# A change to a kernel

A Trainium2 kernel in Tile. Each change is traced through the code before it is run; then its result is given, and at the end why.

## The inputs

From the reference program:

~~~python
D_MODEL = 1024
BATCH = 1
SEQ = 512
DEPTH = 4
CTX_LEN = 256
GRID_W = 64
N_MIXERS = 3
N_CONV_LAYERS = (DEPTH + 2) // N_MIXERS
N_RWKV_LAYERS = (DEPTH + 1) // N_MIXERS
N_ATTN_LAYERS = DEPTH // N_MIXERS
CONV_WIDTH = 31
RWKV_HEAD = 64
RWKV_HEADS = D_MODEL // RWKV_HEAD
DECAY_LORA = 64
ICLR_LORA = 64
ATTN_HEAD = 128
ATTN_Q_HEADS = D_MODEL // 64
ATTN_KV_HEADS = ATTN_Q_HEADS // 2
ATTN_GROUP = ATTN_Q_HEADS // ATTN_KV_HEADS
ATTN_QW = ATTN_Q_HEADS * ATTN_HEAD
ATTN_KVW = ATTN_KV_HEADS * ATTN_HEAD
Q_BLOCK = 128
ROPE_THETA = 10000.0
AXIS_DIM = ATTN_HEAD // 2
NORM_EPS = 1e-6
LN_EPS = 1e-5
GN_EPS = 64e-5
kernel_name = "hybrid_conv_rwkv7_gqa_prefix_dit"
~~~

The reference program's inputs, by name, type and shape:

~~~text
x: float32 [1, 512, 1024]
c: float32 [1, 1024]
ctx: float32 [1, 256, 1024]
c_ctx: float32 [1024]
norm_g: float32 [4, 1024]
mod_w: float32 [4, 1024, 3072]
mod_b: float32 [4, 3072]
conv_w_in: float32 [2, 1024, 3072]
conv_dw: float32 [2, 31, 1024]
conv_db: float32 [2, 1024]
conv_ln_g: float32 [2, 1024]
conv_ln_b: float32 [2, 1024]
conv_w_out: float32 [2, 1024, 1024]
rwkv_mu: float32 [1, 6, 1024]
rwkv_w_r: float32 [1, 1024, 1024]
rwkv_w_k: float32 [1, 1024, 1024]
rwkv_w_v: float32 [1, 1024, 1024]
rwkv_w_g: float32 [1, 1024, 1024]
rwkv_w0: float32 [1, 2, 1024]
rwkv_w1: float32 [1, 2, 1024, 64]
rwkv_w2: float32 [1, 2, 64, 1024]
rwkv_a0: float32 [1, 2, 1024]
rwkv_a1: float32 [1, 2, 1024, 64]
rwkv_a2: float32 [1, 2, 64, 1024]
rwkv_k_k: float32 [1, 1024]
rwkv_k_a: float32 [1, 1024]
rwkv_r_k: float32 [1, 16, 64]
rwkv_ln_g: float32 [1, 1024]
rwkv_ln_b: float32 [1, 1024]
rwkv_w_o: float32 [1, 1024, 1024]
attn_w_in: float32 [1, 1024, 6144]
attn_q_g: float32 [1, 128]
attn_k_g: float32 [1, 128]
attn_w_out: float32 [1, 2048, 1024]
final_g: float32 [1024]
~~~

## The kernel

This version passes the check below. Parts that the changes do not touch are left out, as marked.

~~~python
from contextlib import ExitStack
import numpy as np
import concourse.bass as bass
import concourse.tile as tile
from concourse import mybir
F32 = mybir.dt.float32
F32R = mybir.dt.float32r
AF = mybir.ActivationFunctionType
ALU = mybir.AluOpType
AX = mybir.AxisListType
PSUM = bass.MemoryType.PSUM
DRAM = bass.MemoryType.DRAM
D = 1024
P = 128
NT = D // P
CTX = 256
SEQ = 512
TOK = CTX + SEQ
CW = 31
PAD = CW // 2
DEPTH = 4
C_ID, C_ONE, C_BLK, C_TRI, C_MASK, C_END = 0, 128, 256, 384, 512, 640
def shape_constants():
# ... lines 24 to 30 left out
    c[:, C_MASK:C_MASK + P] = np.tile(m, (2, 1))
# ... lines 32 to 41 left out
class Trunk:
    def __init__(self, tc, I, out, upto=DEPTH, dumps=None):
        self.tc, self.nc, self.I, self.out = tc, tc.nc, I, out
        self.upto, self.dumps = upto, dumps or {}
    marks = None
    def mark(self, label):
        if self.marks is not None:
            self.marks.append((int(self.nc.get_next_instruction_name()[2:]), label))
    def vec(self, name, n=1):
        b = self.vbase[name]
        return self.VT[:, b:b + NT * n]
    def load_vectors(self, ctx):
        nc, tc, I = self.nc, self.tc, self.I
        rows = []
        def add(name, ap, n):
            rows.append((name, ap, n * NT))
# ... lines 58 to 74 left out
        self.VT = self.cp.tile([P, nt * P], F32, name="VT")
        self.vbase = {}
        with tc.tile_pool(name="vr", bufs=1) as vp, tc.tile_pool(name="vps", bufs=2, space=PSUM) as vps:
            VR = vp.tile([P, nt, P], F32, name="VR")
# ... lines 79 to 89 left out
            for t in range(nt):
                ps = vps.tile([P, P], F32, name="vps")
                nc.tensor.transpose(ps, VR[:, t, :], self.ident)
                nc.vector.tensor_copy(self.VT[:, t * P:(t + 1) * P], ps)
    def wload(self, src, kt, cols, lo_eng):
        nc = self.nc
        n = kt * cols
        raw = self.wp.tile([P, 1024], F32, tag="wraw", name="wraw")
        nc.sync.dma_start(raw[:, :n].rearrange("p (k c) -> p k c", c=cols),
                          src.rearrange("(k p) c -> p k c", p=P))
        hi = self.wp.tile([P, 1024], F32R, tag="whi", name="whi")
        nc.scalar.activation(hi[:, :n], raw[:, :n], AF.Copy)
        lo = self.wp.tile([P, 1024], F32R, tag="wlo", name="wlo")
        lo_eng.tensor_tensor(out=lo[:, :n], in0=raw[:, :n], in1=hi.bitcast(F32)[:, :n], op=ALU.subtract)
        return (hi[:, :n].rearrange("p (k c) -> p k c", c=cols),
                lo[:, :n].rearrange("p (k c) -> p k c", c=cols))
    def mm3(self, segs, w, x, kt, m0=0, m=P, k0=0, first=True, last=True):
        nc = self.nc
        (wh, wl), (xh, xl) = w, x
        for k in range(kt):
            for i, (a, b) in enumerate(((wh, xh), (wh, xl), (wl, xh))):
                for ps, ts in segs:
                    nc.tensor.matmul(ps, a[:, k, m0:m0 + m], b[k0 + k][:, ts],
                                     start=first and k == 0 and i == 0,
                                     stop=last and k == kt - 1 and i == 2)
    def modulation(self, i):
# ... lines 116 to 118 left out
        for n in range(6):
            ps = self.ps_s.tile([P, 512], F32, tag="sm", name="mps")
            for h in range(2):
                raw = self.mp.tile([P, 4, 512], F32, tag="mraw", name="mraw")
# ... lines 123 to 128 left out
            row = self.mp.tile([2, 512], F32, tag="mrow", name="mrow")
            nc.vector.tensor_copy(row, ps[0:2, :])
            pt = self.ps_s.tile([P, 512], F32, tag="sm", name="mpt")
# ... lines 132 to 142 left out
    def shift_c(self, i, m, s):
        return self.modT[i][:, m, s:s + 1]
    def gate_c(self, i, m, s):
        return self.modT[i][:, 16 + m, s:s + 1]
    def stat_begin(self, lat_only=False):
        self.stat_ps = self.ps_b.tile([P, 1024], F32, tag="big", name="stat")
        self.stat_segs = [(0, CTX, SEQ)] if lat_only else [(0, CTX, SEQ), (512, 0, CTX)]
    def stat_add(self, m):
        nc = self.nc
        sq = self.tp.tile([P, TOK], F32, tag="sq", name="sq")
        for o, t0, n in self.stat_segs:
            nc.scalar.activation(sq[:, t0:t0 + n], self.xs(m, o // 512), AF.Square)
            nc.tensor.matmul(self.stat_ps[:, o:o + n], self.mean_m, sq[:, t0:t0 + n],
                             start=(m == 0), stop=(m == NT - 1))
    def stat_end(self):
        nc = self.nc
        self.rpool = ExitStack()
        rp = self.rpool.enter_context(self.tc.tile_pool(name="rp", bufs=1, side="right"))
        self.R = R = rp.tile([P, TOK], F32, tag="R", name="R", bufs=1)
        for o, t0, n in self.stat_segs:
            nc.scalar.activation(R[:, t0:t0 + n], self.stat_ps[:, o:o + n], AF.Sqrt, bias=self.eps_n)
            nc.vector.reciprocal(R[:, t0:t0 + n], R[:, t0:t0 + n])
    def segs_of(self, lat_only):
        return [(0, CTX, SEQ)] if lat_only else [(0, CTX, SEQ), (1, 0, CTX)]
    def normed(self, i, R, lat_only):
        nc = self.nc
        out = []
        for m in range(NT):
            hh, hl = self.hhi[:, m, :], self.hlo[:, m, :]
            t = self.tp.tile([P, TOK], F32, tag="t", name="t")
# ... lines 173 to 179 left out
    def conv_layer(self, i, j, lat_only, filler):
        nc, tc, I = self.nc, self.tc, self.I
# ... lines 182 to 195 left out
        with tc.tile_pool(name="cv", bufs=1) as cv, tc.tile_pool(name="cd", bufs=1, space=DRAM) as cd:
            SGD = [cd.tile([P, TOK], F32, name=f"SGD{m}", tag=f"SGD{m}") for m in range(NT)]
            Y = [cv.tile([P, nout], F32, name=f"Y{m}", tag=f"Y{m}") for m in range(NT)]
            hx = self.hx
            for m in range(NT):
                pss = []
                for part in (1, 0, 2):
                    w = self.wload(w_in[:, part * D + m * P: part * D + (m + 1) * P], NT, P, nc.gpsimd)
                    ps = self.ps_b.tile([P, 1024], F32, tag="big", name="cps")
# ... lines 205 to 208 left out
                th = cv.tile([P, 1024], F32, tag="th", name="th")
                nn = 512 + (0 if lat_only else CTX)
                nc.scalar.activation(th[:, :nn], pb[:, :nn], AF.Tanh, scale=0.5)
                yp = cv.tile([P, width], F32, tag="yp", name="yp", bufs=2)
# ... lines 213 to 219 left out
                sg = cv.tile([P, TOK], F32, tag="sg", name="sg", bufs=2)
# ... lines 221 to 227 left out
                a2 = cv.tile([P, nout], F32, tag="a2", name="a2")
                for q in range(npool):
# ... lines 230 to 233 left out
                    else:
                        a3 = cv.tile([P, nout], F32, tag="a3", name="a3")
# ... lines 236 to 245 left out
            pm = self.ps_b.tile([P, 1024], F32, tag="big", name="pm")
            pq = self.ps_b.tile([P, 1024], F32, tag="big", name="pq")
            for m in range(NT):
                sq = self.tp.tile([P, 783], F32, tag="sq", name="sqy")
# ... lines 250 to 258 left out
            mean = cv.tile([P, TOK], F32, tag="a2", name="mean")
            rs = cv.tile([P, TOK], F32, tag="a3", name="rs")
            m2 = self.tp.tile([P, TOK], F32, tag="t", name="m2")
# ... lines 262 to 266 left out
            for m in range(NT):
                z = self.tp.tile([P, TOK], F32, tag="t", name="z")
                sg = cv.tile([P, TOK], F32, tag="sg", name="sg2", bufs=2)
# ... lines 270 to 281 left out
    def out_proj(self, i, w_out, y, segs):
# ... lines 283 to 285 left out
        for m in range(NT):
            w = self.wload(w_out[:, m * P:(m + 1) * P], NT, P, nc.gpsimd)
            ps = self.ps_b.tile([P, 1024], F32, tag="big", name="ops")
# ... lines 289 to 297 left out
    def rwkv_layer(self, i, dr):
        nc, tc, I = self.nc, self.tc, self.I
        keep = lambda n: [dr.tile([P, TOK], F32, name=f"{n}{m}", tag=f"{n}{m}") for m in range(NT)]
        self.dv, self.dbv, self.dg, self.dy = (keep(n) for n in ("dv", "dbv", "dg", "dy"))
        self.dF = [dr.tile([P, 6, TOK], F32, name=f"dF{m}", tag=f"dF{m}") for m in range(NT)]
        self.dvar = dr.tile([2 * NT, TOK], F32, name="dvar", tag="dvar")
# ... lines 304 to 307 left out
        with tc.tile_pool(name="rk", bufs=1) as rk:
            self.T = [rk.tile([P, TOK], F32, name=f"T{d}", tag=f"T{d}") for d in range(2)]
# ... lines 310 to 314 left out
            self.MS = rk.tile([P, 4, NT], F32, name="MS")
# ... lines 316 to 321 left out
            self.KB = rk.tile([P, 2, NT], F32, name="KB")
            nc.vector.tensor_scalar(out=self.KB[:, 0, :], in0=ka, scalar1=-1.0, scalar2=2.0, op0=ALU.mult, op1=ALU.add)
            nc.vector.tensor_scalar(out=self.KB[:, 1, :], in0=ka, scalar1=0.5, scalar2=None, op0=ALU.mult)
            self.a0h = rk.tile([P, 2 * NT], F32, name="a0h")
# ... lines 326 to 336 left out
        with ExitStack() as c3:
            self.open_pools(c3)
            hp = c3.enter_context(tc.tile_pool(name="yp", bufs=1))
            yh = hp.tile([P, NT, TOK], F32R, name="yh")
            yl = hp.tile([P, NT, TOK], F32R, name="yl")
            rs = hp.tile([2 * NT, TOK], F32, name="rs")
# ... lines 343 to 346 left out
            sel = hp.tile([2 * NT, NT, P], F32, name="sel")
            nc.vector.tensor_copy(sel.rearrange("r m (a c) -> r (m a) c", c=64),
                                  self.ident[0:2 * NT, 0:2 * NT].unsqueeze(2).to_broadcast([2 * NT, 2 * NT, 64]))
            for m in range(NT):
                y = self.tp.tile([P, TOK], F32, tag="t", name="yt")
                nc.sync.dma_start(y, self.dy[m])
                g = self.tp.tile([P, 2, TOK], F32, tag="yg", name="yg")
                nc.sync.dma_start(g[:, 0, :], self.dbv[m])
                nc.sync.dma_start(g[:, 1, :], self.dg[m])
                pr = self.ps_b.tile([P, 1024], F32, tag="big", name="pr")
# ... lines 357 to 366 left out
    def rwkv_features(self, i, c1):
        nc, tc, I = self.nc, self.tc, self.I
        hp = c1.enter_context(tc.tile_pool(name="h1", bufs=1))
        self.mark("L1norm")
        W, MB = TOK + 3, 10
        H = [hp.tile([P, W], F32, name=f"H{m}", tag=f"H{m}") for m in range(NT)]
        XX = [hp.tile([P, W - 2], F32, name=f"XX{m}", tag=f"XX{m}") for m in range(NT)]
        segs = [(0, CTX + 1, CTX, SEQ), (1, 0, 0, CTX)]
        for m in range(NT):
# ... lines 376 to 382 left out
            t = self.tp.tile([P, 783], F32, tag="sq", name="nb")
# ... lines 384 to 389 left out
        fp = c1.enter_context(tc.tile_pool(name="f1", bufs=1))
        mu = self.vec("mu", 6)
        class Mix:
            def __init__(mx, n):
                mx.n, mx.h, mx.l = n, [], []
            def step(mx):
# ... lines 396 to 398 left out
                t = self.tp.tile([P, 783], F32, tag="mt", name="mt")
# ... lines 400 to 402 left out
                h = fp.tile([P, W - 2], F32R, tag="mh", name="mh", bufs=MB)
                nc.scalar.activation(h, t, AF.Copy)
                l = fp.tile([P, W - 2], F32R, tag="ml", name="ml", bufs=MB)
# ... lines 406 to 408 left out
            def all(mx):
                for _ in range(NT):
                    mx.step()
                return mx.h, mx.l
        self.mark("L1lora")
        def project(w, x):
            ps = self.ps_b.tile([P, 1024], F32, tag="big", name="pps")
            self.mm3([(ps[:, 0:CTX], slice(0, CTX)), (ps[:, 512:1024], slice(CTX + 1, CTX + 1 + SEQ))], w, x, NT)
            return ps
        psegs = [(0, 0, CTX), (512, CTX, SEQ)]
        def evac(dst, ps, f):
            for o, t0, n in psegs:
                f(dst[:, t0:t0 + n], ps[:, o:o + n], t0, n)
        def lora(x, name):
            wr = self.wp.tile([P, 1024], F32, tag="wraw", name="lraw")
            wv = wr.rearrange("p (k c) -> p k c", c=P)
            for d in range(2):
                nc.sync.dma_start(wv[:, :, 64 * d:64 * d + 64], I[name][0][d].rearrange("(k p) c -> p k c", p=P))
            hi = self.wp.tile([P, 1024], F32R, tag="whi", name="lhi")
            nc.scalar.activation(hi, wr, AF.Copy)
            lo = self.wp.tile([P, 1024], F32R, tag="wlo", name="llo")
            nc.vector.tensor_tensor(out=lo, in0=wr, in1=hi.bitcast(F32), op=ALU.subtract)
            return (hi.rearrange("p (k c) -> p k c", c=P), lo.rearrange("p (k c) -> p k c", c=P)), x
        def wcol(name, m):
            return self.wload(I[name][0][:, m * P:(m + 1) * P], NT, P, nc.vector)
# ... lines 434 to 447 left out
        HA, HB = slice(0, 64), slice(64, 128)
        m1, m4, mk, mv, mr, mg = (Mix(n) for n in (1, 4, 2, 3, 0, 5))
        A2 = fp.tile([P, D], F32, name="A2")
        nc.sync.dma_start(A2, I["rwkv_a2"][0].rearrange("d l c -> (d l) c"))
        AL = fp.tile([P, TOK], F32, name="AL")
# ... lines 453 to 465 left out
        def k_body(m, ps):
            k = self.tp.tile([P, TOK], F32, tag="t", name="k")
            evac(k, ps, lambda d, p, t0, n: nc.scalar.activation(d, p, AF.Copy))
            for n, h in ((1, HA), (0, HB)):
                nc.sync.dma_start(self.dF[m][h, n, :], k[h])
            kp = fp.tile([P, TOK], F32, tag="f0", name="kp", bufs=2)
            nc.gpsimd.tensor_scalar(out=kp, in0=k, scalar1=self.vec("k_k")[:, m:m + 1], scalar2=0.0, op0=ALU.mult, op1=ALU.add)
            sq = self.tp.tile([P, TOK], F32, tag="sq", name="ksq")
            nc.scalar.activation(sq, kp, AF.Square)
            return kp, sq
        def k_post(m, st):
            kp, sq = st
            pn = self.ps_b.tile([P, 1024], F32, tag="big", name="pn")
            rn = fp.tile([P, TOK], F32, tag="f1", name="rn")
            for o, t0, n in psegs:
                nc.tensor.matmul(pn[:, o:o + n], self.blk, sq[:, t0:t0 + n], start=True, stop=True)
                nc.scalar.activation(rn[:, t0:t0 + n], pn[:, o:o + n], AF.Sqrt, bias=self.eps_k)
            nc.vector.reciprocal(rn, rn)
            nc.gpsimd.tensor_tensor(out=kp, in0=kp, in1=rn, op=ALU.mult)
            for n, h in ((0, HA), (1, HB), (2, slice(0, P))):
                nc.sync.dma_start(self.dF[m][h, n, :], kp[h])
        last = phase("L1k", "rwkv_w_k", mk, mv, k_body, k_post, ahead)
        ahead = [wcol("rwkv_w_v", 0), wcol("rwkv_w_v", 1)]
        def v_body(m, ps):
            v = self.tp.tile([P, TOK], F32, tag="t", name="v")
            evac(v, ps, lambda d, p, t0, n: nc.scalar.activation(d, p, AF.Copy))
            nc.sync.dma_start(self.dv[m], v)
            if m == 0:
                last()
        def none(m, st):
            pass
        phase("L1v", "rwkv_w_v", mv, mr, v_body, none, ahead)
        ahead = [wcol("rwkv_w_r", 0), wcol("rwkv_w_r", 1)]
        def r_body(m, ps):
            r = self.tp.tile([P, TOK], F32, tag="t", name="r")
# ... lines 501 to 503 left out
            for d in range(2):
                pa = self.ps_b.tile([P, 1024], F32, tag="big", name="pa")
                w = slice(64 * d, 64 * d + 64)
                t = fp.tile([P, TOK], F32, tag=f"f{d}", name=f"ta{d}", bufs=2 - d)
# ... lines 508 to 513 left out
            k = self.tp.tile([P, TOK], F32, tag="mt2", name="kl")
            for n, h in ((1, HA), (0, HB)):
                nc.sync.dma_start(k[h], self.dF[m][h, n, :])
            q = self.tp.tile([P, TOK], F32, tag="sq", name="q")
            nc.vector.scalar_tensor_tensor(out=q, in0=k, scalar=self.vec("r_k")[:, m:m + 1], in1=r, op0=ALU.mult, op1=ALU.mult)
            u = fp.tile([P, TOK], F32, tag="f2", name="u")
# ... lines 520 to 524 left out
        def r_post(m, q):
            pb = self.ps_b.tile([P, 1024], F32, tag="big", name="pb")
            v = self.tp.tile([P, TOK], F32, tag="mt2", name="vl")
            nc.sync.dma_start(v, self.dv[m])
            bv = fp.tile([P, TOK], F32, tag="f3", name="bv")
            for o, t0, n in psegs:
                nc.tensor.matmul(pb[:, o:o + n], self.blk, q[:, t0:t0 + n], start=True, stop=True)
                nc.vector.tensor_tensor(out=bv[:, t0:t0 + n], in0=pb[:, o:o + n], in1=v[:, t0:t0 + n], op=ALU.mult)
            nc.sync.dma_start(self.dbv[m], bv)
        last2 = phase("L1r", "rwkv_w_r", mr, mg, r_body, r_post, ahead)
        ahead = [wcol("rwkv_w_g", 0), wcol("rwkv_w_g", 1)]
        def g_body(m, ps):
            g = self.tp.tile([P, TOK], F32, tag="t", name="g")
            evac(g, ps, lambda d, p, t0, n: nc.scalar.activation(d, p, AF.Silu))
            nc.sync.dma_start(self.dg[m], g)
            if m == 0:
                last2()
        phase("L1g", "rwkv_w_g", mg, None, g_body, none, ahead)
    def rwkv_scan(self, c2):
        nc, tc = self.nc, self.tc
        C = 64
        HF = 384
        NQ = 6
        EH = -float(np.exp(-0.5))
        tr = c2.enter_context(tc.tile_pool(name="tr", bufs=1))
        sc = c2.enter_context(tc.tile_pool(name="scn", bufs=2))
        ds = c2.enter_context(tc.tile_pool(name="dsc", bufs=2, space=DRAM))
        ps = c2.enter_context(tc.tile_pool(name="pscan", bufs=1, space=PSUM))
        ident = self.ident
        A, B = slice(0, 64), slice(64, 128)
        self.mark("L1scan")
        RW = [sc.tile([P, P], F32, name=f"RW{d}{e}", tag=f"RW{d}{e}", bufs=1) for d in range(2) for e in range(2)]
# ... lines 557 to 560 left out
        ARP = sc.tile([P, NQ, 2 * P], F32, name="ARP", tag="ARP", bufs=1)
        nc.gpsimd.memset(ARP[A, :, P:], 0.0)
        nc.gpsimd.memset(ARP[B, :, 0:P], 0.0)
        V = [sc.tile([P, HF + 2 * C], F32, name=f"V{d}", tag=f"V{d}", bufs=1) for d in range(2)]
# ... lines 565 to 567 left out
        blk2 = sc.tile([P, 2], F32, name="blk2", tag="blk2", bufs=1)
        nc.vector.tensor_copy(blk2, self.blk64[:, ::C])
        def pieces(h, d):
            if d == 0:
                return [(0, h * HF, HF)]
            return [(0, CTX + HF, HF - CTX), (HF - CTX, 0, CTX)] if h == 0 else [(0, CTX, HF)]
        def sm(name, tag="sm", bufs=3):
            return ps.tile([P, 512], F32, tag=tag, name=name, bufs=bufs)
        def aux(name):
            return sm(name, "aux", 1)
        ch = lambda a: a.rearrange("p (q t) -> p q t", t=C)
        def feats(p, h, d, G):
            F = tr.tile([P, 5, HF], F32, tag="F", name="F")
# ... lines 581 to 596 left out
            sg = tr.tile([P, HF], F32, tag="sg", name="sg")
# ... lines 598 to 604 left out
            def slot(s):
                M = tr.tile([P, HF], F32, tag="M", name="M")
                nc.gpsimd.tensor_scalar(out=M, in0=F[:, 4, :], scalar1=self.MS[:, 2 * s + 1, p:p + 1],
                                        scalar2=self.MS[:, 2 * s, p:p + 1], op0=ALU.mult, op1=ALU.add)
                nc.gpsimd.tensor_tensor(out=F[:, s, :], in0=F[:, s, :], in1=M, op=ALU.mult)
            slot(0)
            yield
            Dt = tr.tile([P, NQ, C + 1], F32, tag="Dt", name="Dt")
            iD = tr.tile([P, HF], F32, tag="sg", name="iD")
# ... lines 614 to 618 left out
            G["A", h, d] = Ah = sc.tile([P, NQ, C], F32, tag="A", name="A", bufs=2)
            nc.gpsimd.tensor_tensor(out=Ah, in0=ch(fv[2]), in1=Dt[:, :, 0:C], op=ALU.mult)
            DC = sc.tile([P, NQ], F32, tag="DC", name="DC", bufs=11)
            nc.vector.tensor_copy(DC.unsqueeze(2), Dt[:, :, C:])
            yield
            R = sc.tile([P, NQ, C], F32, tag="R", name="R", bufs=11)
# ... lines 625 to 629 left out
            BK = tr.tile([P, NQ, 2, C], F32, tag="BK", name="BK")
# ... lines 631 to 634 left out
        def grams(p, h, d, G):
            BK = G["BK", h, d]
            GM = sc.tile([P, NQ, 2 * P], F32, tag="GM", name="GM", bufs=10)
            G["GM", h, d] = GM
            pg = {}
            def gram(u):
                if u % 2 == 0:
                    pg[u] = sm("pg").rearrange("p (e c) -> p e c", c=2 * P)
                nc.tensor.matmul(pg[u - u % 2][:, u % 2, :], BK[:, u].rearrange("p s t -> p (s t)"), ARP[:, u, :], start=True, stop=True)
            def mask(u):
                nc.vector.tensor_tensor(out=GM[:, u:u + 2, :].rearrange("p e (a c) -> p (e a) c", c=P),
                                        in0=pg[u].rearrange("p e (a c) -> p (e a) c", c=P),
                                        in1=self.mask.unsqueeze(1).to_broadcast([P, 4, P]), op=ALU.mult)
# ... lines 648 to 655 left out
            yield
            mask(2)
            gram(4)
            yield
            gram(5)
            yield
            BKT = sc.tile([P, NQ, P], F32, tag="BKT", name="BKT", bufs=10)
            G["BKT", h, d] = BKT
            pt = {}
            def turn(u):
                pt[u] = sm("pt").rearrange("p (e c) -> p e c", c=P)
                for e in range(3):
                    nc.tensor.transpose(pt[u][:, e, :], BK[:, u + e].rearrange("p s t -> p (s t)"), ident)
            mask(4)
            u0 = (h * 2 + d) * NQ
            for hd, rows in ((0, A), (1, B)):
                r0, c0 = hd * C, hd * P
                nc.sync.dma_start(G["gw"][hd, u0:u0 + NQ].rearrange("u s t -> s u t"), GM[r0:r0 + 32, :, c0:c0 + C])
                nc.sync.dma_start(G["gn"][hd, u0:u0 + NQ].rearrange("u s t -> s u t"), GM[r0 + 32:r0 + C, :, c0 + 32:c0 + C])
                nc.sync.dma_start(GM[rows, :, c0:c0 + C], G["A", h, d][rows])
            turn(0)
            yield
            nc.scalar.activation(BKT[:, 0:3, :], pt[0][:, 0:3], AF.Copy)
            turn(3)
            yield
            nc.scalar.activation(BKT[:, 3:6, :], pt[3][:, 0:3], AF.Copy)
            yield
        def values(p, h, G):
            VT = sc.tile([P, 2, NQ, P], F32, tag="VT", name="VT", bufs=3)
            G["VT", h] = VT
            pend = None
            for d in range(2):
                if d == 0:
                    dst = V[d][:, C:C + HF]
                else:
                    Vr = tr.tile([P, HF], F32, tag="Vr", name="Vr")
                    dst = Vr
                for o, t0, w in pieces(h, d):
                    nc.sync.dma_start(dst[:, o:o + w], self.dv[p][:, t0:t0 + w])
            yield
            for d in range(2):
                for w0, n in ((0, 4), (4, 3)):
                    pt = aux("pv").rearrange("p (e c) -> p e c", c=P)
                    for e in range(n):
                        w = w0 + e
                        nc.tensor.transpose(pt[:, e, :], V[d][:, w * C:(w + 2) * C], ident)
                    yield
                    na = min(n, NQ - w0)
                    nc.vector.tensor_copy(VT[B, d, w0:w0 + na, 0:C], pt[B, 0:na, 0:C])
                    b0 = 1 if w0 == 0 else 0
                    nc.scalar.activation(VT[A, d, w0 + b0 - 1:w0 + n - 1, C:2 * C], pt[A, b0:n, C:2 * C], AF.Copy)
                    if d == 0 and w0 == 0:
                        nc.scalar.activation(V[1][:, C:C + HF], Vr[:, ::-1], AF.Copy)
                    yield
        def load_inverse(G):
            G["inst"] = inst = tr.tile([P, 32, 32], F32, tag="inst", name="inst")
            for hd in range(2):
                nc.sync.dma_start(inst[hd * 48:hd * 48 + 24], G["gw"][hd][:, :, 0:32])
                nc.sync.dma_start(inst[hd * 48 + 24:hd * 48 + 48], G["gn"][hd])
        def inverse(p, G):
            inst = G["inst"]
            Ti = tr.tile([P, 32, 32], F32, tag="Ti", name="Ti")
            nc.gpsimd.memset(Ti[0:96], 0.0)
            nc.gpsimd.memset(Ti[0:96].rearrange("p a b -> p (a b)")[:, ::33], 1.0)
            Tt = sc.tile([P, 24, C], F32, tag="Tt", name="Tt")
            G["Tt"] = Tt
            for hb in (1, 3):
                nc.gpsimd.memset(Tt[hb * 32:(hb + 1) * 32, :, 0:32], 0.0)
            yield
            for j in range(31):
                n, c = 31 - j, j + 1
                tm = tr.tile([P, 256], F32, tag="tm", name="tm")
                o = tm[0:96, 0:n * c].rearrange("p (a b) -> p a b", b=c)
                nc.vector.tensor_tensor(out=o, in0=inst[0:96, j, j + 1:32].unsqueeze(2).to_broadcast([96, n, c]),
                                        in1=Ti[0:96, j, 0:c].unsqueeze(1).to_broadcast([96, n, c]), op=ALU.mult)
                yield
                nc.vector.tensor_tensor(out=Ti[0:96, j + 1:32, 0:c], in0=Ti[0:96, j + 1:32, 0:c], in1=o, op=ALU.add)
                yield
            nc.vector.tensor_copy(inst[0:96], Ti[0:96].rearrange("p a b -> p b a"))
            td = ds.tile([4, 24, 32, 32], F32, tag="td", name="td")
            ttd = ds.tile([4, 24, 32, 32], F32, tag="ttd", name="ttd")
            nc.sync.dma_start(td.rearrange("a u s t -> (a u) s t"), Ti[0:96])
            nc.sync.dma_start(ttd.rearrange("a u s t -> (a u) s t"), inst[0:96])
            TP = tr.tile([P, 24, 32], F32, tag="TP", name="TP")
            for hb in range(4):
                rows = slice(hb * 32, (hb + 1) * 32)
                if hb % 2 == 0:
                    nc.sync.dma_start(TP[rows], td[hb].rearrange("u s t -> s u t"))
                c0 = (hb % 2) * 32
                nc.sync.dma_start(Tt[rows, :, c0:c0 + 32], ttd[hb].rearrange("u s t -> s u t"))
            G["TP"] = TP
            LO = inst.rearrange("p a b -> p (a b)")[:, 0:24 * 32].rearrange("p (u t) -> p u t", t=32)
            for hd in range(2):
                nc.sync.dma_start(LO[hd * C:hd * C + 32], G["gw"][hd][:, :, 32:C].rearrange("u s t -> s u t"))
            G["LO"] = LO
            yield
        def inverse64(p, G):
            X = TP = G["TP"]
            Tt, LO = G["Tt"], G["LO"]
            px = {}
            def left(g):
                px[g] = aux("px")
                for u in range(12):
                    if u == 6:
                        yield
                    for r0 in (0, 64):
                        nc.tensor.matmul(px[g][r0 + 32:r0 + 64, u * 32:(u + 1) * 32],
                                         LO[r0:r0 + 32, g * 12 + u, :], TP[r0:r0 + 32, g * 12 + u, :],
                                         start=True, stop=True)
            def keep(g):
                for r0 in (32, 96):
                    r = slice(r0, r0 + 32)
                    nc.vector.tensor_copy(X[r, g * 12:g * 12 + 12, :], px[g][r, 0:384].rearrange("p (u c) -> p u c", c=32))
            def right(g):
                for u in range(12):
                    if u == 6:
                        yield
                    for r0 in (0, 64):
                        nc.tensor.matmul(px[g][r0:r0 + 32, u * 32:(u + 1) * 32], X[r0 + 32:r0 + 64, g * 12 + u, :],
                                         Tt[r0 + 32:r0 + 64, g * 12 + u, 32:64], start=True, stop=True)
            def store(g):
                for r0 in (0, 64):
                    r = slice(r0, r0 + 32)
                    nc.scalar.activation(Tt[r, g * 12:g * 12 + 12, 32:64], px[g][r, 0:384].rearrange("p (u c) -> p u c", c=32), AF.Copy)
            for g in range(2):
                yield from left(g)
                yield
                keep(g)
                yield
                yield from right(g)
                yield
                store(g)
                yield
        def scan(p, d, G):
            if d == 0:
                G["O"] = sc.tile([P, TOK], F32, tag="O", name="O")
            O, Tt = G["O"], G["Tt"]
            for i in range(12):
                h, q = divmod(i, NQ)
                VT, GM, R, BKT = (G["VT", h], *(G[n, h, d] for n in ("GM", "R", "BKT")))
                dc = G["DC", h, d][:, q:q + 1]
                hc = lambda hd: slice(hd * C, (hd + 1) * C)
                pc = ps.tile([P, 3, C], F32, tag=f"c{d}", name=f"c{d}")
                pO = ps.tile([P, C], F32, tag=f"o{d}", name=f"o{d}")
# ... lines 800 to 806 left out
                Z = sc.tile([P, C], F32, tag=f"Z{d}", name="Z", bufs=1)
                nc.scalar.activation(Z, pc[:, 0, :], AF.Copy)
                if 0 < i < 11:
                    SD = sc.tile([P, C], F32, tag=f"SD{d}", name="SD", bufs=1)
# ... lines 811 to 827 left out
                if i < 11:
                    h2, q2 = divmod(i + 1, NQ)
                    for hd, own in ((0, A), (1, B)):
                        S = G["VT", h2][own, d, q2, hc(hd)]
# ... lines 832 to 843 left out
        def centre(p, G):
            O = G["O"]
            n = CTX
            pm, sq = {}, {}
            os = [O[:, t * n:(t + 1) * n] for t in range(3)]
            def mean(t):
                pm[t] = aux("gm")
                nc.tensor.matmul(pm[t][:, :n], self.blk64, os[t], start=True, stop=True)
            def take(t):
                nc.vector.tensor_tensor(out=os[t], in0=os[t], in1=pm[t][:, :n], op=ALU.subtract)
            def square(t):
                sq[t] = tr.tile([P, n], F32, tag="osq", name="osq")
                nc.scalar.activation(sq[t], os[t], AF.Square)
            def var(t):
                pm[t] = aux("gv")
                nc.tensor.matmul(pm[t][0:2, :n], blk2, sq[t], start=True, stop=True)
            def keep(t):
                vr = tr.tile([2, n], F32, tag="vr", name="vr")
                nc.scalar.activation(vr, pm[t][0:2, :n], AF.Copy)
                nc.sync.dma_start(self.dvar[2 * p:2 * p + 2, t * n:(t + 1) * n], vr)
            for unit in ((mean, 0), (take, 0), (mean, 1), (take, 1, square, 0), (), (var, 0), (keep, 0, square, 1), (mean, 2),
                         (take, 2), (var, 1), (keep, 1, square, 2), (), (var, 2), (keep, 2)):
                for f, t in zip(unit[::2], unit[1::2]):
                    f(t)
                yield
            nc.sync.dma_start(self.dy[p], O)
            yield
        def named(g, label):
            while True:
                self.mark(label)
                try:
                    v = next(g)
                except StopIteration:
                    return
                yield v
        GS = [{} for _ in range(NT)]
        for p in range(NT):
            GS[p]["gw"] = ds.tile([2, 24, 32, C], F32, tag="gw", name="gw", bufs=3)
            GS[p]["gn"] = ds.tile([2, 24, 32, 32], F32, tag="gn", name="gn", bufs=3)
        quarters = [(p, h, d) for p in range(NT) for h in range(2) for d in range(2)]
        empty = lambda: iter(())
        fg = [named(feats(*q, GS[q[0]]), f"feats{n}") for n, q in enumerate(quarters)]
        gg = [named(grams(*q, GS[q[0]]), f"grams{n}") for n, q in enumerate(quarters)]
        FEATS = {1: 0, 3: 1, 5: 2, 7: 3, 9: 4, 10: 5, 12: 6, 16: 7, 17: 8}
        GRAMS = (2, 4, 6, 8, 10, 12, 13, 14, 15)
        def stream():
            if fg:
                next(fg[0])
            for n in range(-1, len(quarters)):
                for s in range(18):
                    if s == 17:
                        if n + 2 < len(quarters):
                            next(fg[n + 2])
                    else:
                        if s in GRAMS and n >= 0:
                            next(gg[n])
                        if s in FEATS and n + 1 < len(quarters):
                            next(fg[n + 1])
                    yield
        def side(p):
            nxt = 0 <= p + 1 < NT
            G = GS[p + 1] if nxt else None
            early, late = {}, {}
            def run(g, slots, plan):
                for s in slots:
                    plan.setdefault(s, []).append(lambda g=g: next(g, None))
            if nxt:
                iv = named(inverse(p + 1, G), f"inverse{p + 1}")
                late.setdefault(0, []).append(lambda: load_inverse(G))
                run(iv, [3], late)
                for k in range(62):
                    h = 8 + (k * 86) // 62
                    run(iv, [h // 2], early if h % 2 == 0 else late)
                run(iv, [52], late)
                run(named(values(p + 1, 0, G), f"values{p + 1}"), [0] + list(range(24, 32)), late)
                run(named(values(p + 1, 1, G), f"values{p + 1}"), [38] + list(range(46, 54)), late)
                run(named(inverse64(p + 1, G), f"inverse64{p + 1}"), range(60, 72), late)
            if 1 <= p < NT:
                run(named(centre(p - 1, GS[p - 1]), f"centre{p - 1}"), range(8, 24), late)
            for s in range(72):
                for plan in (early, late):
                    for f in plan.get(s, ()):
                        f()
                    yield
        LAG = 6
        with tc.manual_schedule(engines={nc.tensor.engine, nc.vector.engine, nc.scalar.engine, nc.gpsimd.engine}):
            X = stream()
            for _ in range(5 * 18):
                next(X)
            chain = {p: [named(scan(p, d, GS[p]), f"scan{p}") for d in range(2)] for p in range(NT)}
            for p in range(-1, NT + 1):
                Y = side(p)
                for s in range(72 if p < NT else LAG):
                    c = chain.get(p if s >= LAG else p - 1)
                    if c:
                        next(c[s % 2])
                    next(Y)
                    if c:
                        next(c[s % 2])
                    next(X, None)
                    next(Y)
            for _ in named(centre(NT - 1, GS[NT - 1]), f"centre{NT - 1}"):
                pass
    def open_x(self):
        self.xpool = ExitStack()
        self.xcpool = ExitStack()
        xp = self.xpool.enter_context(self.tc.tile_pool(name="xp", bufs=1, side="right"))
        self.xl = [xp.tile([P, SEQ], F32, name=f"xl{m}", tag=f"xl{m}") for m in range(NT)]
        xc = self.xcpool.enter_context(self.tc.tile_pool(name="xcp", bufs=1, side="right"))
        self.xc = [xc.tile([P, CTX], F32, name=f"xc{m}", tag=f"xc{m}") for m in range(NT)]
    def xs(self, m, s):
        return self.xc[m] if s else self.xl[m]
    def open_pools(self, c):
        self.ps_b = c.enter_context(self.tc.tile_pool(name="ps_b", bufs=3, space=PSUM))
        self.ps_s = c.enter_context(self.tc.tile_pool(name="ps_s", bufs=2, space=PSUM))
        self.wp = c.enter_context(self.tc.tile_pool(name="wp", bufs=3))
        self.tp = c.enter_context(self.tc.tile_pool(name="tp", bufs=2))
    def dump_x(self, name, s):
        if name not in self.dumps:
            return
        for m in range(NT):
            self.nc.sync.dma_start(self.dumps[name][m * P:(m + 1) * P, :], self.xs(m, s))
    def build(self, ctx):
        nc, tc, I = self.nc, self.tc, self.I
        self.cp = cp = ctx.enter_context(tc.tile_pool(name="const", bufs=1))
        C = cp.tile([P, C_END], F32, name="C")
        nc.sync.dma_start(C, I["consts"])
        self.ident = C[:, C_ID:C_ID + P]
        self.blk, self.tri, self.mask = C[:, C_BLK:C_BLK + P], C[:, C_TRI:C_TRI + P], C[:, C_MASK:C_MASK + P]
        self.mean_m = cp.tile([P, P], F32, name="mean_m")
        nc.vector.memset(self.mean_m, 1.0 / D)
        self.blk64 = cp.tile([P, P], F32, name="blk64")
        nc.vector.tensor_scalar(out=self.blk64, in0=self.blk, scalar1=1.0 / 64, scalar2=None, op0=ALU.mult)
        eps = cp.tile([P, 4], F32, name="eps")
# ... lines 978 to 980 left out
        self.modT = [cp.tile([P, 24, 2], F32, name=f"modT{i}", tag=f"modT{i}") for i in range(DEPTH)]
        self.gs = [cp.tile([P, NT, 2], F32, name=f"gs{i}", tag=f"gs{i}") for i in range(DEPTH)]
        self.load_vectors(ctx)
        self.sc = cp.tile([P, NT, 2], F32, name="sc")
# ... lines 985 to 990 left out
        with ExitStack() as c0:
            self.open_pools(c0)
            self.mp = c0.enter_context(tc.tile_pool(name="mp", bufs=2))
            hp = c0.enter_context(tc.tile_pool(name="hp", bufs=1))
            self.hhi = hp.tile([P, NT, TOK], F32R, name="hhi")
            self.hlo = hp.tile([P, NT, TOK], F32R, name="hlo")
            self.hx = ([self.hhi[:, m, :] for m in range(NT)], [self.hlo[:, m, :] for m in range(NT)])
            mod0 = self.modulation(0)
            with tc.tile_pool(name="xin", bufs=2) as xin:
                for t in range(TOK // P):
                    xt = xin.tile([P, D], F32, name="xt")
                    src = I["ctx"][0][t * P:(t + 1) * P, :] if t < 2 else I["x"][0][(t - 2) * P:(t - 1) * P, :]
                    nc.sync.dma_start(xt, src)
                    for g in range(2):
                        ps = self.ps_s.tile([P, 512], F32, tag="sm", name="xps")
# ... lines 1006 to 1018 left out
            def fill():
                for i in range(1, DEPTH):
                    yield from self.modulation(i)
# ... lines 1022 to 1026 left out
        with tc.tile_pool(name="dr", bufs=1, space=DRAM) as dr:
# ... lines 1028 to 1036 left out
        with ExitStack() as c3:
            self.open_pools(c3)
            hp = c3.enter_context(tc.tile_pool(name="hp", bufs=1))
            self.hhi = hp.tile([P, NT, TOK], F32R, name="hhi3")
            self.hlo = hp.tile([P, NT, TOK], F32R, name="hlo3")
# ... lines 1042 to 1044 left out
    def final(self, c3):
        nc, tc = self.nc, self.tc
        self.mark("final")
        fp = c3.enter_context(tc.tile_pool(name="fp", bufs=2))
        fg = fp.tile([P, D], F32, name="fg", bufs=1)
        nc.sync.dma_start(fg, self.I["final_g"].rearrange("(a d) -> a d", a=1).partition_broadcast(P).rearrange("p a d -> p (a d)"))
        for t in range(SEQ // P):
            ps = self.ps_b.tile([P, D], F32, tag="big", name="fps")
            for m in range(NT):
                nc.tensor.transpose(ps[:, m * P:(m + 1) * P], self.xl[m][:, t * P:(t + 1) * P], self.ident)
            o = fp.tile([P, D], F32, tag="fo", name="fo")
            ss = fp.tile([P, 2], F32, tag="ss", name="ss")
# ... lines 1057 to 1061 left out
    def attn_layer(self, i):
        nc, tc, I = self.nc, self.tc, self.I
        HD, QW, KVW = 128, 2048, 1024
        SCALE = HD ** -0.5
        w_in, w_out = I["attn_w_in"][0], I["attn_w_out"][0]
        with ExitStack() as c:
            self.ps_b = c.enter_context(tc.tile_pool(name="aps_b", bufs=2, space=PSUM))
            sm = c.enter_context(tc.tile_pool(name="aps_s", bufs=4, space=PSUM))
            hp = c.enter_context(tc.tile_pool(name="ah", bufs=1))
            self.mark("L2norm")
            self.hhi = hp.tile([P, NT, TOK], F32R, name="hhi2")
            self.hlo = hp.tile([P, NT, TOK], F32R, name="hlo2")
            hx = ([self.hhi[:, m, :] for m in range(NT)], [self.hlo[:, m, :] for m in range(NT)])
            with tc.tile_pool(name="atp", bufs=2) as self.tp:
# ... lines 1076 to 1079 left out
            self.wp = c.enter_context(tc.tile_pool(name="awp", bufs=2))
            self.tp = c.enter_context(tc.tile_pool(name="atq", bufs=1))
            cs = c.enter_context(tc.tile_pool(name="acs", bufs=1))
            ap = c.enter_context(tc.tile_pool(name="ap", bufs=1))
            tabs = {}
            with tc.tile_pool(name="agn", bufs=1) as gp:
                rt = gp.tile([P, 2, 4, HD], F32, name="rt")
                for n in range(2):
                    nc.sync.dma_start(rt[:, n], I["rope"][n].rearrange("(t p) d -> p t d", p=P))
                for nm in ("q", "k"):
                    g = cs.tile([P, HD], F32, name=f"g{nm}", tag=f"g{nm}")
                    nc.sync.dma_start(g, I[f"attn_{nm}_g"].partition_broadcast(P).rearrange("p a d -> p (a d)"))
                    sw = gp.tile([P, HD], F32, name=f"sw{nm}", tag=f"sw{nm}")
# ... lines 1093 to 1095 left out
                    for n, gg in ((0, g), (1, sw)):
                        t = cs.tile([P, 4, HD], F32, name=f"tab{nm}{n}", tag=f"tab{nm}{n}")
# ... lines 1098 to 1100 left out
            def project_tok(c0, toks):
                banks = [sm.tile([P, 2, 256], F32, tag="sm", name="pj") for _ in range((len(toks) + 1) // 2)]
# ... lines 1103 to 1113 left out
            def rms_heads(outs, raw, ss):
                for n, (o, t) in enumerate(outs):
                    nc.vector.tensor_copy(raw[:, n, :], o)
                    for hd in range(2):
                        j = ap.tile([P, HD], F32, tag="junk", name="junk", bufs=2)
                        nc.scalar.activation(j, o[:, hd * HD:(hd + 1) * HD], AF.Square, accum_out=ss[:, n, hd:hd + 1])
            def rope_to(raw, ss, n, lt, nm):
# ... lines 1121 to 1128 left out
                t1 = ap.tile([P, 2, HD], F32, tag="t1", name="t1")
                nc.vector.tensor_tensor(out=t1, in0=rv, in1=tabs[nm, 0][:, lt].unsqueeze(1).to_broadcast([P, 2, HD]), op=ALU.mult)
                t2 = ap.tile([P, 2, HD], F32, tag="t2", name="t2")
# ... lines 1132 to 1138 left out
            def split(hi, lo, src):
                nc.scalar.activation(hi, src, AF.Copy)
                nc.vector.tensor_tensor(out=lo, in0=src, in1=hi.bitcast(F32), op=ALU.subtract)
            def rstd(ss, n):
                nc.scalar.activation(ss[:, :n], ss[:, :n], AF.Sqrt, scale=1.0 / HD, bias=self.eps_n)
                nc.vector.reciprocal(ss[:, :n], ss[:, :n])
            for g in range(4):
                self.mark(f"L2kv{g}")
                outs = project_tok(QW + g * 256, range(6))
                rawk = ap.tile([P, 6, 256], F32, tag="rawk", name="rawk")
                ss = ap.tile([P, 6, 2], F32, tag="ssk", name="ssk")
                rms_heads(outs, rawk, ss)
                outs = project_tok(QW + KVW + g * 256, range(6))
                Vh = ap.tile([P, 6, 256], F32R, tag="Vh", name="Vh")
                Vl = ap.tile([P, 6, 256], F32R, tag="Vl", name="Vl")
# ... lines 1154 to 1158 left out
                Kh = ap.tile([P, 2, TOK], F32R, tag="Kh", name="Kh")
                Kl = ap.tile([P, 2, TOK], F32R, tag="Kl", name="Kl")
                for hd in range(2):
                    for t0, n in ((0, 4), (4, 2)):
                        pt = sm.tile([P, 4, P], F32, tag="sm", name="kt")
# ... lines 1164 to 1167 left out
                OGh = ap.tile([P, 4, SEQ], F32R, tag="OGh", name="OGh")
                OGl = ap.tile([P, 4, SEQ], F32R, tag="OGl", name="OGl")
# ... lines 1170 to 1172 left out
                def queries(kv):
                    outs = project_tok(g * 512 + kv * 256, range(2, 6))
                    rawq = ap.tile([P, 4, 256], F32, tag="rawq", name="rawq")
                    ss = ap.tile([P, 4, 2], F32, tag="ssq", name="ssq")
# ... lines 1177 to 1180 left out
                    for hd in range(2):
                        pt = sm.tile([P, 4, P], F32, tag="sm", name="qt")
                        for e in range(4):
                            nc.tensor.transpose(pt[:, e, :], rawq[:, e, hd * HD:(hd + 1) * HD], self.ident)
                        qh = ap.tile([P, SEQ], F32R, tag="qh", name="qh", bufs=2)
                        ql = ap.tile([P, SEQ], F32R, tag="ql", name="ql", bufs=2)
                        split(qh, ql, pt.rearrange("p a b -> p (a b)"))
                        heads[2 * kv + hd] = (qh, ql)
                def scores(n):
# ... lines 1190 to 1192 left out
                    for qt in range(4):
                        qs = slice(qt * P, (qt + 1) * P)
                        ps = self.ps_b.tile([P, 1024], F32, tag="big", name="sps")
# ... lines 1196 to 1198 left out
                        st = ap.tile([P, 4], F32, tag="st", name="st", bufs=4)
                        nc.vector.tensor_reduce(out=st[:, 0:1], in_=ps[:, :TOK], op=ALU.max, axis=AX.X)
                        nc.vector.tensor_scalar(out=st[:, 1:2], in0=st[:, 0:1], scalar1=-SCALE, scalar2=None, op0=ALU.mult)
                        p = ap.tile([P, TOK], F32, tag="P", name="Pm", bufs=4)
# ... lines 1203 to 1207 left out
                def attend(n, Pr):
                    kv = n // 2
                    w = self.wload(w_in[:, QW + 2 * KVW + (g * 4 + n) * HD:QW + 2 * KVW + (g * 4 + n + 1) * HD], NT, HD, nc.gpsimd)
                    pg = sm.tile([P, SEQ], F32, tag="sm", name="pgt")
                    self.mm3([(pg, slice(CTX, TOK))], w, hx, NT)
                    th = ap.tile([P, SEQ], F32, tag="th", name="th")
                    nc.scalar.activation(th, pg, AF.Tanh, scale=0.5)
                    nc.vector.scalar_tensor_tensor(out=th, in0=th, scalar=1.0, in1=pg, op0=ALU.add, op1=ALU.mult)
                    po = sm.tile([P, SEQ], F32, tag="sm", name="po")
                    for kt in range(6):
                        pt = sm.tile([P, 4, P], F32, tag="sm", name="ptp")
                        for qt in range(4):
                            nc.tensor.transpose(pt[:, qt, :], Pr[qt][:, kt * P:(kt + 1) * P], self.ident)
                        ph = ap.tile([P, SEQ], F32R, tag="ph", name="ph", bufs=2)
                        pl = ap.tile([P, SEQ], F32R, tag="pl", name="pl", bufs=2)
# ... lines 1223 to 1226 left out
                    og = ap.tile([P, SEQ], F32, tag="og", name="og")
# ... lines 1228 to 1240 left out
                for m2 in range(0, NT, 2):
                    w = self.wload(w_out[g * 512:(g + 1) * 512, m2 * P:(m2 + 2) * P], 4, 256, nc.gpsimd)
                    for e in range(2):
                        m = m2 + e
                        ps = sm.tile([P, SEQ], F32, tag="sm", name="pop")
# ... lines 1246 to 1252 left out
def trunk(tc, I, out, upto=DEPTH, dumps=None):
    with ExitStack() as ctx:
        t = Trunk(tc, I, out, upto, dumps)
        t.build(ctx)
        t.rpool.close()
        t.xcpool.close()
        t.xpool.close()
_INS = ['x', 'c', 'ctx', 'c_ctx', 'norm_g', 'mod_w', 'mod_b',
# ... lines 1261 to 1265 left out
def kernel(**inputs):
# ... lines 1267 to 1272 left out
    arrays, I = {}, {}
    for name, a in given.items():
        arrays[f"in_{name}_dram"] = a
        I[name] = nc.dram_tensor(f"in_{name}_dram", a.shape, mybir.dt.from_np(a.dtype), kind="ExternalInput").ap()
    out = nc.dram_tensor("out_0_dram", (1, SEQ, D), F32, kind="ExternalOutput").ap()
# ... lines 1278 to 1282 left out
~~~

## The check

Each version is built for the chip and then run in the instruction-level simulator with its race detector on. The run must end, and the outputs must be finite and agree with the reference within bounds. A version can fail by a data race, a semaphore race, a deadlock, NaN or inf, wrong values, a read of memory that it has not written, or a refusal by the build. The simulator fills memory that was never written with NaN and refuses most reads of bytes that still belong to an earlier tile. Tile gives a tile its slot at its first write; tiles of one tag take their slots in the order in which the code first writes them, while other ready work may be reordered; a deadlock over slots is found when the kernel is built.

## Change 1, to the kernel above

~~~diff
--- before.py
+++ after.py
@@ -708,7 +708,7 @@
                         nc.scalar.activation(V[1][:, C:C + HF], Vr[:, ::-1], AF.Copy)
                     yield
         def load_inverse(G):
-            G["inst"] = inst = tr.tile([P, 32, 32], F32, tag="inst", name="inst")
+            G["inst"] = inst = tr.tile([P, 32, 32], F32, tag="inst", name="inst", bufs=2)
             for hd in range(2):
                 nc.sync.dma_start(inst[hd * 48:hd * 48 + 24], G["gw"][hd][:, :, 0:32])
                 nc.sync.dma_start(inst[hd * 48 + 24:hd * 48 + 48], G["gn"][hd])
@@ -915,11 +915,14 @@
                     h = 8 + (k * 86) // 62
                     run(iv, [h // 2], early if h % 2 == 0 else late)
                 run(iv, [52], late)
-                run(named(values(p + 1, 0, G), f"values{p + 1}"), [0] + list(range(24, 32)), late)
+                run(named(values(p + 1, 0, G), f"values{p + 1}"), [10] + list(range(35, 43)), late)
                 run(named(values(p + 1, 1, G), f"values{p + 1}"), [38] + list(range(46, 54)), late)
-                run(named(inverse64(p + 1, G), f"inverse64{p + 1}"), range(60, 72), late)
+                i64 = G["i64"] = named(inverse64(p + 1, G), f"inverse64{p + 1}")
+                run(i64, range(66, 72), late)
+            if 0 <= p < NT:
+                run(GS[p]["i64"], range(1, 19, 3), late)
             if 1 <= p < NT:
-                run(named(centre(p - 1, GS[p - 1]), f"centre{p - 1}"), range(8, 24), late)
+                run(named(centre(p - 1, GS[p - 1]), f"centre{p - 1}"), range(18, 34), late)
             for s in range(72):
                 for plan in (early, late):
                     for f in plan.get(s, ()):
~~~

### Trace

1. Hunks in order.
   - `inst` gets `bufs=2` in `tr`, 4096 bytes more per partition.
   - The first step of `values(p+1, 0)` moves from slot 0 to 10, the others from 24..31 to 35..42 (`V`, `Vr`, `VT`, PSUM tag `aux`).
   - `inverse64` takes slots 66..71 of `side(p)`, then 1, 4, 7, 10, 13, 16 of the next `side` (`aux`, `inst` as `LO`, `TP`, `Tt`).
   - `centre` moves from 8..23 to 18..33 (`aux`, `O`, `osq`, `vr`).

2. Does six plus six match the generator? Per `g`, `left` yields mid-way, then come yields after it, after `keep`, mid-`right`, after `right` and after `store`: six. Thus g=0 ends with `store(0)` at 71, and g=1 runs from slot 1 to `store(1)` at 16. `range(1,19,3)` has exactly six entries.

3. Is the handle always there? `G["i64"]` is set in `side(-1)` for GS[0] and in `side(6)` for GS[7]. `0 <= p < NT` reads it in `side(0)` to `side(7)`, and `side(8)` skips it. Each body starts only after the previous side has been stepped.

4. Does `scan` read Tt before g=1 is stored? `grams` numbers units `u0 = (h * 2 + d) * NQ`, so h=0 is units 0..11 (g=0) and h=1 is 12..23. The loop gives 144 scan calls per head pair, 72 per direction for 12 chunks: six calls per chunk. Chain p starts at slot 6 and reaches i=6 near slot 42. Store(1) is at slot 16. Part of `scan` is left out, but the unit numbering gives a margin of 26 slots.

5. `aux` has one slot. Could another user fall between `left` and `right` on the tensor queue? In slots 1..16 the side work is inverse (no PSUM) and, at 10, only the DMA step of `values`. `centre` opens at 18, after store at 16; its last `keep` is unit 13, slot 31. The `pv` tiles use 35..42, then 46..53, and `px[0]` opens at 66. No pair interleaves. `grams` uses `sm`; the hidden part of `feats` shows no `aux` use.

6. Is `LO` overwritten? It is a view of `inst`, now last read by `left(1)` at slot 4 of the next side, while `load_inverse` writes the next `inst` at slot 0. With two slots the load takes the other buffer, whose holder was last read a whole side earlier. With one slot this would have been a cycle or at least a wait; `bufs=2` closes it. `TP` has one slot, held until `right(1)` at 13; the next TP is written at the end of the inverse, long after. `Tt` has two: the first memset of head p+1 at slot 3 waits for scan p-1, as its placement before did.

7. `V[0]`: values h=0 transposes it at 35 and 37; values h=1 issues its DMA at 38, after the h=0 entry in the same list. V[1] is refilled for h=0 at 36 and read at 39 and 41; h=1 refills it at 47. `Vr` is read at 36 and rewritten at 38. Tile tracks these accesses and adds the waits.

8. `VT` has three slots. (p+1,0) is first written at 36 and takes the slot of (p-1,1), which scan p-1 finishes at about slot 6. (p+1,1) at 47 takes (p,0), done near 42, as before. `O` has two slots: centre(p-1) ends by 33, and O(p+1) starts in the following side.

9. Is there room? Visible `scn`: GM 61440, BKT 30720, R 16896, VT 18432, Tt 12288, A 3072, ARP 6144, V 4096, O 6144, RW 2048, Z and SD 1024, DC and small near 400: about 162700 bytes. Visible `tr` with two inst: 7680 + 1536 + 1536 + 1560 + 3072 + 1536 + 8192 + 4096 + 1024 + 3072 + 1024 + 1024 = 35352. `rk` shows about 6400, constants about 4700 plus 512 per `VT` column tile. That is roughly 209200 plus a few KiB against the approximately 208 KiB (212992) that the Trainium skill's SBUF page gives. The `VT` size lies in lines left out, so the total cannot be closed; it is tight but no overrun is shown.

10. PSUM is unchanged at 3 + 1 + 4 = 8 banks. No new operand form appears; left and right keep their separate 32-row quadrants.

11. Every ordering step closes. The riskiest access is `LO` read past the next `load_inverse`, closed by `bufs=2`; the remaining doubt is the 4 KiB of space, a possible build refusal. The forecast is a pass.

Verdict before the run: it passes the check (chance of passing: 72 in 100).

### Result

The version passed the check.

## Why change 1 passed

A near version deadlocked:

~~~text
DeadlockException: Deadlock detected!
Tile Vr_8813 (needed by I-8814, InstDMACopy from kernel.py::694) is waiting for a slot of tag 'Vr' (without tag= or offset=, a tile's tag is its name) of pool 'tr' (bufs=1); all of that tag's slots are held by Vr_8212.
Tile F_8488 (needed by I-8489, InstDMACopy from kernel.py::582) is waiting for a slot of tag 'F' (without tag= or offset=, a tile's tag is its name) of pool 'tr' (bufs=1); all of that tag's slots are held by F_8188.
Tile gm_8321 (needed by I-8322, InstMatmult from kernel.py::851) is waiting for a slot of tag 'aux' of pool 'pscan' (bufs=1); all of that tag's slots are held by px_8227.
[cut]
~~~

From that version to this one:

~~~diff
--- before.py
+++ after.py
@@ -916,5 +916,5 @@
                     run(iv, [h // 2], early if h % 2 == 0 else late)
                 run(iv, [52], late)
-                run(named(values(p + 1, 0, G), f"values{p + 1}"), [0] + list(range(24, 32)), late)
+                run(named(values(p + 1, 0, G), f"values{p + 1}"), [10] + list(range(35, 43)), late)
                 run(named(values(p + 1, 1, G), f"values{p + 1}"), [38] + list(range(46, 54)), late)
                 i64 = G["i64"] = named(inverse64(p + 1, G), f"inverse64{p + 1}")
@@ -923,5 +923,5 @@
                 run(GS[p]["i64"], range(1, 19, 3), late)
             if 1 <= p < NT:
-                run(named(centre(p - 1, GS[p - 1]), f"centre{p - 1}"), range(8, 24), late)
+                run(named(centre(p - 1, GS[p - 1]), f"centre{p - 1}"), range(18, 34), late)
             for s in range(72):
                 for plan in (early, late):
~~~

The easiest place to break is the single `aux` bank: `sm(name, "aux", 1)`. `inverse64` writes `px[1]` at slot 1, reads it in `keep` at 7, writes it again in `right` at 10 and 13, and frees it after `store` at 16.

The near version ran `centre` over `range(8, 24)`. Its first `gm` matmul stood at slot 8, ahead of `right(1)` in the tensor order that `manual_schedule` keeps. `gm` needed the slot, and the slot needed matmuls queued behind `gm`. The message names it: `gm_8321` waits for `aux`, held by `px_8227`. The waits on `Vr` and `F` are likely downstream.

This version opens `centre` at 18, two slots after the store. Its 14 units then use `aux` until slot 31, so `values` at the old 24 to 31 would fall among them (not run). The move to 35 to 42 keeps it clear, and `values` of the second half starts its transposes at 46.

The rule comes from the code and the message: with one slot, no other tile of the tag may be first written between a holder's first write and last use on the same ordered engine. The build found that deadlock, so nothing reached a chip.

The trace in hindsight. The forecast was right. Step 5 decided it: it put `px[1]` at 1 to 16, `centre` at 18 to 31 and `values` at 35 to 42, all of which recount correctly. 

Step 6's "With one slot this would have been a cycle" is an assertion that no printed run tests: with `bufs=1` the load would wait for `left(1)` at slot 4, and the trace follows no edge back from there. The deciding lines for a cycle lie partly in left-out `scan` code.

Steps 4 and 5 rest on left-out lines of `scan` and `feats`. Step 9's sums recount, but its total lacks the `VT` size; the pass settles the space doubt.

To carry over. When work is moved between slots of a hand-ordered schedule, list for each single-slot tag the span from first write to last use, and check that no other user's first write falls inside it.
